# A change to a kernel

A Trainium2 kernel in raw Bass. Each change is traced through the code before it is run; then its result is given, and at the end why.

## The inputs

From the reference program:

~~~python
D_MODEL = 2048
BATCH = 1
SEQ = 256
DEPTH = 1
GRID_W = 64
CTX_LEN = 256
F32 = jnp.float32
N_BRANCH = 4
RMS_EPS = 1e-6
CONV_DIM = 512
CONV_WIDTH = 31
LN_EPS = 1e-5
SSD_HEADS = 12
SSD_HEAD_DIM = 64
SSD_DIM = SSD_HEADS * SSD_HEAD_DIM
SSD_GROUPS = 4
SSD_STATE = 128
SSD_CONV = 5
SSD_CHUNK = 128
SSD_XBC = SSD_DIM + 2 * SSD_GROUPS * SSD_STATE
SSD_IN = SSD_DIM + SSD_XBC + 2 * SSD_HEADS
FOURIER_GROUPS = 4
FOURIER_GROUP_DIM = 128
FOURIER_DIM = FOURIER_GROUPS * FOURIER_GROUP_DIM
RWKV_HEADS = 8
RWKV_HEAD_DIM = 64
RWKV_DIM = RWKV_HEADS * RWKV_HEAD_DIM
DECAY_LORA = 64
ICL_LORA = 64
GATE_LORA = 128
GN_EPS = 64e-5
RWKV_IN = 3 * RWKV_DIM + 2 * DECAY_LORA + ICL_LORA + GATE_LORA
RWKV_OFFSETS = [RWKV_DIM, 2 * RWKV_DIM, 3 * RWKV_DIM, 3 * RWKV_DIM + DECAY_LORA, 3 * RWKV_DIM + 2 * DECAY_LORA, 3 * RWKV_DIM + 2 * DECAY_LORA + ICL_LORA]
REC_IN = SSD_IN + RWKV_IN
IN_DIM = REC_IN + 2 * CONV_DIM + FOURIER_DIM + N_BRANCH * D_MODEL
D_FF = 4 * D_MODEL
def setup_inputs(seed=0):
    out = dict(first_inputs(seed))
    for name, value in second_inputs(seed + 1).items():
        if name != "x":
            out[name + "_2"] = value
    return out
def setup_inputs(seed=0):
    import zlib
    import numpy as np
    out = dict(_drawn_inputs(seed))
    spreads = {}
    factors = {'rwkv_k_k': 3.94,
     'b_ada_2': 8.0,
     'g_mix_2': 7.969,
     'b_f_2': 3.07,
     'pool_scale_2': 8.0,
     'lru_conv_b_2': 200.0,
     'lru_wa_2': 6.148,
     'lru_ba_2': 200.0,
     'lru_bi_2': 200.0,
     'lru_lambda_2': 2.819,
     'g_ffn_2': 7.356,
     'ffn_conv_b_2': 53.02}
    for name, (base, spread) in spreads.items():
        noise = np.random.default_rng([zlib.crc32(name.encode()), seed]).standard_normal(out[name].shape)
        drawn = base * np.exp(spread * noise) if base else spread * noise
        out[name] = __import__('jax').numpy.asarray(drawn.astype(out[name].dtype))
    for name, factor in factors.items():
        out[name] = (out[name] * factor).astype(out[name].dtype)
    return out
~~~

## The kernel

This version passes the check below. Parts that the changes do not touch are left out, as marked.

~~~python
from contextlib import ExitStack
import numpy as np
import concourse.bass as bass
from concourse import mybir
ALU = mybir.AluOpType
ACT = mybir.ActivationFunctionType
AX = mybir.AxisListType
F32 = mybir.dt.float32
F32R = mybir.dt.float32r
P = 128
D = 2048
T = 256
KT = D // P
# ... lines 14 to 21 left out
RW_H, RW_N, RW_DIM = 8, 64, 512
RW_C = 64
LORA, GATE_LORA = 64, 128
RW_IN = 3 * RW_DIM + 3 * LORA + GATE_LORA
# ... lines 26 to 43 left out
SLOTS = 4
G_SLOTS = 2
UNIT = KT * P
# ... lines 47 to 72 left out
SMALLS, SMALL_N = offsets([("w_aldt", KT * 88), ("w2", RW_DIM), ("a2", RW_DIM), ("g2", RW_DIM)])
SMALLS2, SMALL2_N = offsets([("wf", KT * 32), ("pool_w", 4 * P), ("lru_wa", 4 * P), ("lru_wi", 4 * P)])
def shape_constants():
# ... lines 76 to 102 left out
    both = np.stack([np.cos(w), -np.sin(w)])
# ... lines 104 to 112 left out
        self.eng, self.sem, self.n = eng, sem, 0
# ... lines 114 to 119 left out
class Banks:
    def __init__(self, full, free):
        self.full, self.free, self.used = full, free, [0] * len(full)
    def take(self, bank, n=1):
        first = self.used[bank]
        self.used[bank] += n
        return bank, first
def branch_kernel(nc, x_t, ctx_t, vecs, consts, smalls, smalls2, c_rows, mod_u, mod_r, ada_r, conv_u, ssd_u, rw_u, gate_u, bo_u, wo_u,
                  mlp_u, in2_u, out2_u, ffn_u, down2_u, out_t):
    ctx = ExitStack()
    with ctx:
        def sb(name, shape):
            return ctx.enter_context(nc.sbuf_tensor(name, shape, F32))
        def sem(name):
            return ctx.enter_context(nc.semaphore(name))
# ... lines 135 to 144 left out
        rows_buf, c_row = rows4[:, 0:G_SLOTS, :], rows4[:, G_SLOTS:, :]
# ... lines 146 to 151 left out
        WORK = (nc.sbuf_bytes_remaining // 4) // 8 * 8 - 8
        work, work_parts = sb_and_parts("work", [P, WORK])
        ps = ctx.enter_context(nc.psum_tensor("ps", [P, 8, 512], F32))
# ... lines 155 to 162 left out
        def w(at, n, **kw):
            v = work[:, at:at + n]
            assert at + n <= WORK, (at, n, WORK)
            if kw:
                names = list(kw)
                v = v.rearrange("p (" + " ".join(names) + " z) -> p " + " ".join(names) + " z", **kw)
            return v
# ... lines 170 to 175 left out
        w_ready = [sem(f"w_ready{s}") for s in range(SLOTS)]
        w_used = sem("w_used")
        bk = Banks([sem(f"bank_full{b}") for b in range(8)], [sem(f"bank_free{b}") for b in range(8)])
# ... lines 179 to 185 left out
        def emptied(use, ins):
            ins.then_inc(bk.free[use[0]], 1)
        def evacuated(eng, use):
            eng.wait_ge(bk.free[use[0]], use[1] + 1)
        def acquire(pe, use, it=None, k=0):
            if it is not None:
                pe.wait_ge(bk.free[use[0]], it * k + use[1])
            elif use[1] > 0:
                pe.wait_ge(bk.free[use[0]], use[1])
        def unit_done(eng, u, it=0, k=0):
            eng.wait_ge(w_used, u + 1 + (it * k if k else 0))
        units = [0]
        def segment(n):
            at = units[0]
            units[0] += n
            return at
        def slot(n):
            return ring[:, n % SLOTS, :]
        def fetch(sp, src, at, n, size=UNIT):
            def one(j, it, wait):
                u = at + j
                if wait:
                    sp.wait_ge(w_used, u - SLOTS + 1 + (4 * it if it is not None else 0))
                i = j if it is None else j + 4 * it
                sp.dma_start(slot(u)[:, 0:size], src[i][:, 0:size]).then_inc(w_ready[u % SLOTS], 16)
            first = 0
            if at < SLOTS:
                for j in range(SLOTS):
                    one(j, None, False)
                first = SLOTS
            if n - first >= 8:
                rounds = (n - first) // 4
                with sp.Fori(0, rounds) as it:
                    for j in range(4):
                        one(first + j, it, True)
                first += 4 * rounds
            for j in range(first, n):
                one(j, None, True)
        def unit_ready(pe, u, it=0):
            pe.wait_ge(w_ready[u % SLOTS], 16 * (u // SLOTS + 1) + 16 * it)
        def wtile(u, kt):
            return slot(u)[:, kt * P:(kt + 1) * P]
# ... lines 228 to 243 left out
        def mod_block(pe, b):
            use = block_use(b)
            acquire(pe, use)
            for q in range(4):
# ... lines 248 to 252 left out
                mm.then_inc(w_used, 1)
# ... lines 254 to 265 left out
        def fetch_rows(pool, src, first, n):
            with pool.Fori(0, n // G_SLOTS) as it:
                for j in range(G_SLOTS):
                    pool.wait_ge(row_free, it * G_SLOTS + (first + j + 1))
                    pool.dma_start(rows_buf[:, j, :], src[it * G_SLOTS + j]).then_inc(rows_ready[j], 16)
        def column(dve, dst, bias, row, tile, k, it=None, step=0):
            j = tile % G_SLOTS
            off = it * step if it is not None else 0
            dve.wait_ge(rows_ready[j], off * 16 // G_SLOTS + 16 * (tile // G_SLOTS + 1) if it is None else
# ... lines 275 to 285 left out
        class Mod:
            def sync(sp):
                fetch(sp, mod_u, seg_mod0, 32)
            def scalar(act, own):
# ... lines 290 to 294 left out
                act.activation(csT[:, :, :].rearrange("p k c -> p (k c)"), vec("c"), ACT.Sigmoid).then_inc(c_sig, 1)
            def vector(dve, own):
                dve.sem_inc(row_free, G_SLOTS)
                dve.sem_inc(col_done, G_SLOTS)
# ... lines 299 to 318 left out
        class Norm0:
            def scalar(act, own):
# ... lines 321 to 339 left out
                act.activation(rows_buf[:, :, :], c_row[:, :, :], ACT.Sigmoid).then_inc(c_row_sig, 1)
# ... lines 341 to 351 left out
            def vector(dve, own):
# ... lines 353 to 355 left out
                for b in range(BLOCKS):
# ... lines 357 to 362 left out
                    if b >= BLOCKS // 2:
                        dve.sem_inc(mods0, 1)
# ... lines 365 to 374 left out
                dve.tensor_tensor(c_row[:, :, :], c_row[:, :, :], rows_buf[:, :, :], ALU.mult).then_inc(c_row_silu, 1)
        def shift_block(act, b):
            act.wait_ge(mods0, b + 1 - BLOCKS // 2)
            act.wait_ge(h_scaled, 8 * (b - BLOCKS // 2 + 1))
            for c in range(2):
# ... lines 380 to 386 stand in the diff
                    acquire(pe, uses[o], it, k)
# ... lines 388 to 393 stand in the diff
            return hT[:, kt, :]
        def pair(b):
            return [ps[:, b, 0:T], ps[:, b, T:]]
        seg_cf = segment(12)
        cf_use = [bk.take(n % 2) for n in range(6)]
# ... lines 399 to 423 left out
        class ConvFft:
            def sync(sp):
                fetch(sp, conv_u, seg_cf, 12)
            def tensor(pe, own):
# ... lines 428 to 437 left out
                for g in range(FT):
# ... lines 439 to 442 left out
                    for i in range(2):
                        for l in range(TT):
                            at = (i * TT + l) * T
                            mm = pe.matmul(ps[:, b, g % 2 * T:(g % 2 + 1) * T], z1[:, g, l, i * P:(i + 1) * P],
# ... lines 447 to 452 stand in the diff
                acquire(pe, use)
                for t in range(CT):
                    mm = pe.matmul(ps[:, 7, 0:T], kc("ones"), src[:, t, :], start=t == 0, stop=t == CT - 1)
                mm.then_inc(bk.full[7], 1)
            def scalar(act, own):
                for n in range(6):
                    unit_done(act, seg_cf + 2 * n + 1)
                    i = n % 2 * 2
                    dst, f = ((sgT, ACT.Sigmoid), (valT, ACT.Copy), (ufT, ACT.Copy))[n // 2]
# ... lines 462 to 537 left out
        seg_ssd = segment(20)
        ssd_uses = [[bk.take(n % 2)] for n in range(3)] + [[bk.take(0), bk.take(1)] for _ in range(5)] + \
# ... lines 540 to 543 left out
        pad_zero, pad_in, conv5, silu5, a_ready, sp_abs, sp_e, sp_u, sp_ln, dt_done = (sem(n) for n in (
# ... lines 545 to 550 left out
        class SsdIn:
            def sync(sp):
                fetch(sp, ssd_u, seg_ssd, 20)
# ... lines 554 to 556 left out
            def tensor(pe, own):
# ... lines 558 to 562 left out
                mm.then_inc(bk.full[3], 1)
# ... lines 564 to 570 stand in the diff
                        for a in range(NT):
# ... lines 572 to 579 stand in the diff
                    at = a * 2 * H2
                    pe.matmul(ps[:, 4, at:at + SSD_H], kc("upto"), a_s[:, a, 0:SSD_H], start=True, stop=True)
# ... lines 582 to 587 stand in the diff
                    for g in range(SSD_G):
# ... lines 589 to 598 left out
            def scalar(act, own):
# ... lines 600 to 609 left out
                for n in range(3, 10):
                    unit_done(act, seg_ssd + 2 * n + 1)
                    for o in range(2):
                        t = 2 * (n - 3) + o
                        r = t % 2
                        if t == 0:
                            act.wait_ge(pad_zero, 1)
# ... lines 617 to 650 left out
            def vector(dve, own):
# ... lines 652 to 661 left out
                dve.sem_inc(pad_zero, 1)
# ... lines 663 to 715 left out
        use_st = [[(bk.take(3 + 2 * d), bk.take(4 + 2 * d)) for d in range(2)] for _ in range(3)]
        use_l, use_y, use_off, use_yt = {}, {}, {}, {}
        for a in range(TT):
            for q in range(3):
                for d in range(2):
                    use_l[a, q, d] = bk.take((7, 3)[d])
            use_y[a] = (bk.take(4), bk.take(5))
            for d in range(2):
                use_off[a, d] = (bk.take(6), bk.take(7))
            use_yt[a] = (bk.take(3), bk.take(4))
        use_ssdvar = bk.take(5)
        xdd_ready, st_ready, m_ready, y_ready, yz_ready, ysq, ssd_ready = (sem(n) for n in (
# ... lines 728 to 738 stand in the diff
                            acquire(pe, use)
# ... lines 740 to 743 left out
                for a in range(TT):
                    for q in range(3):
                        for d in range(2):
# ... lines 747 to 750 left out
                            for h in range(4):
                                col = d * SSD_H + 4 * q + h
# ... lines 753 to 758 stand in the diff
                        if h % 8 == 0:
                            acquire(pe, use_y[a][h // 8])
# ... lines 761 to 766 stand in the diff
                            use = use_off[a, d][h]
                            acquire(pe, use)
                            for g in range(2):
                                gg = 2 * h + g
# ... lines 771 to 776 stand in the diff
                        if n % 4 == 0:
                            acquire(pe, use)
# ... lines 779 to 784 stand in the diff
                    mm = pe.matmul(ps[:, 5, 0:T], kc("ones"), ssq[:, n, :], start=n == 0, stop=n == ST - 1)
                mm.then_inc(bk.full[5], 1)
            def scalar(act, own):
                act.wait_ge(exps_ready, 3)
                n = 0
                for a in range(TT):
                    for q in range(3):
                        for d in range(2):
# ... lines 793 to 796 left out
                            for h in range(4):
                                col = d * SSD_H + 4 * q + h
                                ins = act.activation(lq[:, d, h * P:(h + 1) * P], ps[:, use[0], h * P:(h + 1) * P], ACT.Exp,
# ... lines 800 to 809 stand in the diff
                own.settle()
                for n in use_tr:
                    evacuated(dve, n)
                for n in range(3):
# ... lines 814 to 821 left out
                    for d in range(2):
                        a = ORDER[d][n][0]
                        first = (0, 1)[d]
# ... lines 825 to 841 left out
                        dve.sem_inc(st_ready, 1)
                for a in range(TT):
# ... lines 844 to 882 left out
                    dve.sem_inc(y_ready, 1)
# ... lines 884 to 890 left out
                    dve.sem_inc(yz_ready, 1)
# ... lines 892 to 919 left out
        seg_rw = segment(14)
        rw_uses = [[bk.take(n % 2)] for n in range(2)] + [[bk.take(0), bk.take(1)] for _ in range(5)]
        rot = [0]
        def aux():
            rot[0] += 1
            return bk.take(3 + rot[0] % 5)
        use_vt = [aux() for _ in range(NT)]
        use_a = [aux() for _ in range(RT)]
        use_g = [aux() for _ in range(2)]
        use_kk = [aux() for _ in range(RT)]
        use_bonus = [aux() for _ in range(2)]
        rpad_zero, rpad_in, shifted, lora_ready, al_ready, gl_ready, kk_raw, kk_sq, kk_ready, rk_ready, prep_ready = (sem(n) for n in (
            "rpad_zero", "rpad_in", "shifted", "lora_ready", "al_ready", "gl_ready", "kk_raw", "kk_sq", "kk_ready", "rk_ready",
            "prep_ready"))
        R_TILES = 15
        def shift_dst(t):
            if t < RT:
# ... lines 937 to 940 left out
                return vT[:, t - 2 * RT, :]
# ... lines 942 to 948 stand in the diff
                    outs = [ps[:, 0, :], ps[:, 1, :]] if both else pair(n % 2)
                    gemm_pair(pe, seg_rw + 2 * n, both_rhs if both else main_rhs, outs, rw_uses[n])
                for a in range(NT):
                    pe.wait_ge(shifted, 3 * RT)
# ... lines 953 to 956 left out
                pe.wait_ge(al_ready, 1)
# ... lines 958 to 961 left out
                pe.wait_ge(gl_ready, 1)
# ... lines 963 to 969 left out
                fill(pe, 12)
                for j in range(RT):
                    pe.wait_ge(kk_sq, j + 1)
                    acquire(pe, use_kk[j])
                    pe.matmul(ps[:, use_kk[j][0], :], kc("blk"), sq_r[:, j % 2, :], start=True, stop=True).then_inc(bk.full[use_kk[j][0]], 1)
                fill(pe, 12)
                for j in range(RT):
# ... lines 977 to 979 left out
                    pe.wait_ge(rk_ready, j + 1)
                    mm = pe.matmul(ps[:, use[0], j % 2 * T:(j % 2 + 1) * T], kc("blk"), rk_t[:, j, :], start=True, stop=True)
                    if j % 2:
                        mm.then_inc(bk.full[use[0]], 1)
            def scalar(act, own):
                act.wait_ge(rpad_zero, 1)
                for t in range(R_TILES):
                    n, o = t // 2, t % 2
                    rows = P if t < 14 else LORA
                    pad = rpads[0:rows, t % 2]
                    if t >= 2:
                        act.wait_ge(shifted, t - 1)
                    if t < 14:
                        unit_done(act, seg_rw + 2 * n + 1)
# ... lines 994 to 999 left out
                    if ctx_too:
                        ins.then_inc(rpad_in, 1)
# ... lines 1002 to 1004 left out
                    else:
                        ins.then_inc(rpad_in, 1)
                act.wait_ge(shifted, 13)
                act.activation(lora_t, lora_t, ACT.Tanh).then_inc(lora_ready, 1)
                act.wait_ge(shifted, 14)
                act.activation(gl_r, gl_r, ACT.Sigmoid).then_inc(gl_ready, 1)
# ... lines 1011 to 1019 left out
                for j in range(RT):
                    act.wait_ge(kk_raw, j + 1)
                    if j >= 2:
                        full(act, use_kk[j - 2])
                    act.activation(sq_r[:, j % 2, :].rearrange("p (c t) -> p c t", c=2), kkT(j), ACT.Square).then_inc(kk_sq, 1)
                for j in range(RT):
                    full(act, use_kk[j])
                    if j == 1:
                        act.wait_ge(rk_ready, RT)
                    if j >= 2:
                        act.wait_ge(kk_ready, j - 1)
                    emptied(use_kk[j], act.activation((rt_r, t1_r)[j % 2], ps[:, use_kk[j][0], :], ACT.Sqrt, bias=eps(EPS_KK)))
            def vector(dve, own):
                dve.wait_ge(ssd_ready, ST)
                own.step(dve.memset(rpads.rearrange("p r c t -> p (r c t)"), 0.0))
                own.settle()
                dve.sem_inc(rpad_zero, 1)
                pads_in = 0
                for t in range(R_TILES):
                    n, o = t // 2, t % 2
                    rows = P if t < 14 else LORA
# ... lines 1041 to 1046 left out
                    if pads_in:
                        dve.wait_ge(rpad_in, pads_in)
# ... lines 1049 to 1054 left out
                    if t:
                        dve.wait_ge(shifted, t)
# ... lines 1057 to 1060 left out
                    dve.scalar_tensor_tensor(dst, tmp, vec("mu", t, t + 1)[0:rows], mid, ALU.mult, ALU.add).then_inc(shifted, 1)
                    first_columns(dve, 1 if n < 2 else 3 if n < 6 else 0)
                dve.wait_ge(shifted, R_TILES)
                dve.sem_inc(al_ready, 1)
                for j in range(RT):
                    own.step(dve.tensor_scalar(kkT(j), kT[:, j, :].rearrange("p (c t) -> p c t", c=2), vec("k_k", j, j + 1), None, ALU.mult))
                    own.settle()
                    dve.sem_inc(kk_raw, 1)
# ... lines 1069 to 1075 left out
                for j in range(RT):
                    dve.scalar_tensor_tensor(rk_t[:, j, :], rT[:, j, :], vec("r_k", j, j + 1), kT[:, j, 0:T], ALU.mult, ALU.mult).then_inc(rk_ready, 1)
                for j in range(RT):
# ... lines 1079 to 1082 left out
                    dve.tensor_tensor(kkT(j), kkT(j), rt.rearrange("p (c t) -> p c t", c=2), ALU.mult).then_inc(kk_ready, 1)
                    dve.wait_ge(kk_ready, j + 1)
# ... lines 1085 to 1091 left out
                dve.sem_inc(prep_ready, 1)
        CH = T // RW_C
        UN, UC = 4 * P, 4 * RW_C
        def d_mem(d):
# ... lines 1096 to 1099 left out
            free = WORK - SMALL_N + SMALLS["a2"][0]
# ... lines 1101 to 1104 left out
        assert G0 + 2304 + 2 * BIG_N <= WORK - SMALL_N + SMALLS["w2"][0]
# ... lines 1106 to 1147 stand in the diff
        rounds = []
# ... lines 1149 to 1199 left out
        def dir_cols(v, d):
# ... lines 1201 to 1212 stand in the diff
                def decays(r):
                    j, half = ROUNDS[r]
# ... lines 1215 to 1220 left out
                fill(pe, 24)
                pe.wait_ge(prep_ready, 1)
                for r, (j, half) in enumerate(ROUNDS):
# ... lines 1224 to 1226 left out
                    def products(uses, left, right):
                        for h in range(2):
                            acquire(pe, uses[h])
                        for i, (d, a) in enumerate(UNITS):
                            for odd in range(2):
                                for h in range(2):
                                    mm = pe.matmul(ps[hrows(odd), uses[h][0], blk(i)], MEM[d][0][left][hrows(h), chunk(a, odd)],
                                                   MEM[d][0][right][hrows(h), chunk(a, odd)], start=True, stop=True)
                                    if i == len(UNITS) - 1 and odd == 1:
                                        mm.then_inc(bk.full[uses[h][0]], 1)
# ... lines 1237 to 1243 left out
                    def half_squares(use, left, right, s, flip):
                        acquire(pe, use)
                        for i, (d, a) in enumerate(UNITS):
                            for odd in range(2):
                                rows = hrows(odd)
# ... lines 1249 to 1255 stand in the diff
                    products(u["m"], 0, 1)
                    for d in range(2):
# ... lines 1258 to 1260 left out
                        for a in range(TT):
# ... lines 1262 to 1268 stand in the diff
                            pe.wait_ge(rsem["q_ready"][h], 5 * r + n + 1)
                            if n == 0:
                                pe.wait_ge(rsem["t_init"][h], 2 * r + 2)
                            else:
# ... lines 1273 to 1286 stand in the diff
                        mm = pe.transpose(ps[:, use[0], blk4(i)], MEM[d][0][0][:, blk4(a)], kc("ident"))
# ... lines 1288 to 1360 left out
                    fill(pe, 3)
                    for odd in range(2):
# ... lines 1363 to 1369 stand in the diff
                            i = TT * d + c // 2
# ... lines 1371 to 1396 left out
            def scalar(act, own):
# ... lines 1398 to 1413 left out
                act.wait_ge(prep_ready, 1)
                for r, (j, half) in enumerate(ROUNDS):
                    u = rounds[r]
                    if r:
                        last = rounds[r - 1]
# ... lines 1419 to 1457 left out
            def vector(dve, own):
# ... lines 1459 to 1469 left out
                for r, (j, half) in enumerate(ROUNDS):
                    u = rounds[r]
                    if half:
                        for d in range(2):
                            own.step(dve.memset(MEM[d][2][:, 0, :], 0.0))
                            own.settle()
                            dve.sem_inc(rsem["s_zero"][d], 1)
# ... lines 1477 to 1643 left out
        seg_merge = segment(4 * PAIRS2)
# ... lines 1645 to 1665 left out
        def unit_high(u):
            if u >= MERGE_END:
                return w_high[:, u % SLOTS, :]
            if u % SLOTS == 2:
                return w_high[:, 2, :]
            if u % SLOTS == 3:
                return work_parts[:, H0:H0 + UNIT]
            i = u % SLOTS
            if u < seg_merge + SLOTS:
# ... lines 1675 to 1677 left out
        class Merge:
            def sync(sp):
                for p in range(PAIRS2):
                    for n in range(2):
# ... lines 1682 to 1688 stand in the diff
                    if p == 0:
                        keep_gate(sp, FILLS - 1)
                    if p:
                        sp.wait_ge(bk.full[6], use_bo[3][1] + p)
                    else:
                        for h in range(2):
                            full(sp, rounds[-1]["y"][h])
                    sp.dma_start(bo_buf.rearrange("p k n -> p (k n)"), bo_u[p]).then_inc(bo_ready, 16)
                    if p:
                        sp.wait_ge(merged, p)
                    else:
                        sp.wait_ge(fill_stored, 16 * FILLS)
                    for n, b in enumerate(KEPT):
                        sp.dma_start(gates[:, b, :], gate_kept[2 * p + n]).then_inc(kept_in, 16)
            def tensor(pe, own):
                fill(pe, 2 * FILLS * KT - fills_read[0])
                for p in range(PAIRS2):
                    for n in range(2):
                        use = gate_use(p, n)
                        acquire(pe, use)
                        for o in range(2):
                            u = merge_unit(p, n, o)
                            pe.wait_ge(w_split, u - SPLIT0 + 1)
                            for kt in range(KT):
                                if u == seg_merge and kt % 4 == 0:
                                    pe.wait_ge(h_split, kt // 4 + 1)
                                columns = slice(kt * P, (kt + 1) * P)
                                high, low = unit_high(u)[:, columns], ring_parts[:, u % SLOTS, columns]
# ... lines 1717 to 1720 left out
                            mm.then_inc(w_used, 1)
# ... lines 1722 to 1740 left out
            def scalar(act, own):
# ... lines 1742 to 1749 left out
                fill_gates(act, FILLS - 1, FILLS)
                for p in range(PAIRS2):
                    act.wait_ge(merged, p)
                    for n, b in enumerate(GATED):
                        for o in range(2):
                            u = merge_unit(p, n, o)
                            if u == seg_merge + 1:
# ... lines 1757 to 1759 left out
                        unit_done(act, merge_unit(p, n, 1))
                        emptied(gate_use(p, n), act.activation(gates[:, b, :], ps[:, n, :], ACT.Sigmoid))
                        if p == 0 and n == 0:
                            RwOut.scalar_out(act, own)
                            act.wait_ge(rw_ready, RT)
                            round_unit(act, seg_merge + 1 + AHEAD_ACT)
            def gpsimd(pool, own):
                pool.wait_ge(fill_stored, 16 * FILLS)
                pool.wait_ge(rw_ready, RT)
                fetch_rows(pool, ada_r, ADA0, MERGE_ROWS)
                pool.wait_ge(w_used, MERGE_END)
                pool.dma_start(xT[:, :, :], x_t).then_inc(x_again, 16)
            def vector(dve, own):
                RwOut.vector_sums(dve, own)
                rest_unit(dve, seg_merge)
                unit_done(dve, seg_merge - 1)
# ... lines 1776 to 1778 left out
                for n in range(1, AHEAD_DVE):
                    rest_unit(dve, seg_merge + n)
                RwOut.vector_scaled(dve, own)
                m_pairs = m_all.rearrange("p (j o) t -> p j o t", o=2)
                for p in range(PAIRS2):
# ... lines 1784 to 1839 left out
        class Rms:
# ... lines 1841 to 1848 left out
            def tensor(self, pe):
                acquire(pe, self.use)
                for kt in range(KT):
                    if kt % self.step == 0:
                        pe.wait_ge(nsq, self.first + kt // self.step + 1)
                    mm = pe.matmul(ps[:, self.use[0], 0:T], kc("ones"), self.squares[:, kt, :], start=kt == 0, stop=kt == KT - 1)
                mm.then_inc(bk.full[self.use[0]], 1)
            def scalar(self, act, squared=False):
                if not squared:
                    for n in range(NPAIR):
                        self.ready(act, n)
                        both = slice(2 * n, 2 * n + 2)
                        act.activation(self.squares[:, both, :], self.src[:, both, :], ACT.Square).then_inc(nsq, 1)
# ... lines 1862 to 1892 left out
        def round_unit(act, u, off=0, size=UNIT):
            act.wait_ge(w_ready[u % SLOTS], 16 * (u // SLOTS + 1) + off * (16 // SLOTS))
            act.activation(unit_high(u)[:, 0:size], slot(u)[:, 0:size], ACT.Copy).then_inc(hi_done, 1)
# ... lines 1896 to 1904 left out
        def unit_products(pe, u, use, x, off=0, it=None, k=0, kts=KT, split=None, ready=None):
            both, top, low_half = x
# ... lines 1907 to 1922 left out
            mm.then_inc(w_used, 1)
# ... lines 1924 to 1950 left out
        class Mix:
            def sync(sp):
                fetch(sp, wo_u, seg_wo, KT)
                sp.wait_ge(merged, PAIRS2)
                sp.dma_start(smallw2, smalls2).then_inc(smalls2_in, 16)
# ... lines 1956 to 1972 left out
            def vector(dve, own):
                dve.wait_ge(merged, PAIRS2)
# ... lines 1975 to 1999 left out
        class Mlp:
            def sync(sp):
                fetch(sp, mlp_u, seg_mlp, QUARTERS * 2 * KT)
# ... lines 2003 to 2023 left out
            def vector(dve, own):
# ... lines 2025 to 2027 left out
                dve.sem_inc(act_split, 2)
                dve.sem_inc(late_free, 1)
                dve.sem_inc(late_done, 1)
# ... lines 2031 to 2066 left out
            def sync(sp):
                fetch(sp, in2_u, seg_in2, 36)
# ... lines 2069 to 2397 left out
        class Ffn2:
            def sync(sp):
                fetch(sp, out2_u, seg_out2, KT)
                first = 0
                for n, tiles in enumerate(PARTS2):
                    fetch(sp, ffn_u[2 * first:2 * (first + tiles)], seg_ffn[n], 2 * tiles)
                    fetch(sp, down2_u[KT * n:KT * (n + 1)], seg_dn[n], KT, size=tiles * P)
                    first += tiles
                for n in range(0, KT, 4):
                    sp.wait_ge(out_done, n + 4)
                    sp.dma_start(out_t[:, n:n + 4, :], y3[:, n:n + 4, :]).then_inc(x_in, 16)
                sp.wait_ge(x_in, 32 + KT // 4 * 16)
# ... lines 2410 to 2427 left out
            def scalar(act, own):
# ... lines 2429 to 2435 left out
                first = 0
                for n, tiles in enumerate(PARTS2):
# ... lines 2438 to 2455 left out
                    act.wait_ge(gmul, first + tiles)
# ... lines 2457 to 2465 left out
            def vector(dve, own):
# ... lines 2467 to 2481 left out
                dve.sem_inc(gpad_zero, 1)
# ... lines 2483 to 2485 left out
                dve.sem_inc(gact, 2)
                dve.wait_ge(nadd, 3 * KT)
                own.settle()
                first = 0
                for n, tiles in enumerate(PARTS2):
                    def multiply(at, r):
                        dve.wait_ge(gsilu, at + 1)
                        dve.wait_ge(bk.free[1], at - first + (use_ffn[n][1][1] + 1))
# ... lines 2494 to 2537 left out
                    rest_hidden(first + tiles - 1, tiles - 1, 1)
# ... lines 2539 to 2541 left out
                    first += tiles
# ... lines 2543 to 2548 left out
        with nc.Block() as block:
            @block.sync
            def _(sp):
# ... lines 2552 to 2557 stand in the diff
                Mix.sync(sp)
# ... lines 2559 to 2562 left out
            def _(pe):
# ... lines 2564 to 2566 left out
                ConvFft.tensor(pe, own)
                SsdIn.tensor(pe, own)
                SsdScan.tensor(pe, own)
# ... lines 2570 to 2634 left out
def lay_out(i):
# ... lines 2636 to 2690 left out
    first = 0
# ... lines 2692 to 2694 left out
    return dict(
# ... lines 2696 to 2700 left out
        rw_u=by_units(np.concatenate([w_in[:, rw:rw + lo + 2 * LORA], w_in[:, rw + lo + 3 * LORA:rw + RW_IN]], 1)),
        gate_u=by_units(gates), bo_u=by_units(bo, 2 * P), wo_u=by_units(i["w_o"][0]), mlp_u=mlp,
# ... lines 2703 to 2715 left out
~~~

## The check

Each version is built for the chip and then run in the instruction-level simulator with its race detector on. The run must end, and the outputs must be finite and agree with the reference within bounds. A version can fail by a data race, a semaphore race, a deadlock, NaN or inf, wrong values, a read of memory that it has not written, or a refusal by the build. The simulator fills memory that was never written with NaN and refuses most reads of bytes that still belong to an earlier tile.

## Change 1, to the kernel above

~~~diff
--- before.py
+++ after.py
@@ -380,7 +380,7 @@
                 for kt in range(block_tile(b), block_tile(b) + 4):
                     act.activation(hT[:, kt, c * T:(c + 1) * T], hT[:, kt, c * T:(c + 1) * T], ACT.Identity,
                                    bias=modT[:, kt, c:c + 1]).then_inc(h_ready, 1)
-        def gemm_pair(pe, u, rhs, outs, uses, it=None, k=0, step=0):
+        def gemm_pair(pe, u, rhs, outs, uses, it=None, k=0, step=0, between=None):
             for o in range(2):
                 unit_ready(pe, u + o, it * (step // SLOTS) if it is not None else 0)
                 if o < len(uses):
@@ -388,6 +388,8 @@
                 for kt in range(KT):
                     mm = pe.matmul(outs[o], wtile(u + o, kt), rhs(kt), start=kt == 0, stop=kt == KT - 1)
                 mm.then_inc(w_used, 1)
+                if between is not None and o == 0:
+                    between(pe)
         def main_rhs(kt):
             return hT[:, kt, 0:T]
         def both_rhs(kt):
@@ -447,6 +449,8 @@
                                            kc("dft_l", at, at + T), start=i + l == 0, stop=i + l == TT)
                     if g % 2:
                         mm.then_inc(bk.full[b], 1)
+            def tensor_mean(pe):
+                ConvFft.tensor_norm(pe, 0)
             def tensor_norm(pe, n):
                 s, src, use = ((conv_steps, cacc, use_mu), (conv_sq, csq, use_var))[n]
                 pe.wait_ge(s, 1)
@@ -564,7 +568,8 @@
                 for n in range(10):
                     both = 3 <= n < 8
                     outs = [ps[:, 0, :], ps[:, 1, :]] if both else pair(ssd_uses[n][0][0])
-                    gemm_pair(pe, seg_ssd + 2 * n, both_rhs if both else main_rhs, outs, ssd_uses[n])
+                    gemm_pair(pe, seg_ssd + 2 * n, both_rhs if both else main_rhs, outs, ssd_uses[n],
+                              between=ConvFft.tensor_mean if n == 1 else None)
                     if n == 2:
                         evacuated(pe, use_al)
                         acquire(pe, use_dt)
@@ -572,8 +577,9 @@
                             mm = pe.matmul(ps[:, 4, a * H2:(a + 1) * H2], al_dt_raw[LORA:, a * P:(a + 1) * P],
                                            kc("ident", LORA, LORA + H2)[LORA:LORA + H2], start=True, stop=True)
                         mm.then_inc(bk.full[4], 1)
-                    if n < 2:
-                        ConvFft.tensor_norm(pe, n)
+                    if n == 1:
+                        ConvFft.tensor_norm(pe, 1)
+                fill(pe, 16)
                 pe.wait_ge(a_ready, 1)
                 acquire(pe, use_cs)
                 for a in range(NT):
@@ -582,6 +588,7 @@
                     pe.matmul(ps[:, 4, at + SSD_H:at + H2], kc("from"), a_s[:, a, SSD_H:], start=True, stop=True)
                     mm = pe.matmul(ps[:, 4, at + H2:at + 2 * H2], kc("ones"), a_s[:, a, :], start=True, stop=True)
                 mm.then_inc(bk.full[4], 1)
+                fill(pe, 17)
                 pe.wait_ge(silu5, XT_TILES)
                 for a in range(TT):
                     acquire(pe, use_cb[a])
@@ -728,11 +735,64 @@
             "xdd_ready", "st_ready", "m_ready", "y_ready", "yz_ready", "ysq", "ssd_ready"))
         srt = w(E0, T)
         ssq = w(S0 + 5632, ST * T, a=ST)
+        PAIRS2 = KT // 2
+        FILLS, SSD_FILLS = 2 * PAIRS2, 3
+        FILL_PREP, FILL_ROUND, FILL_EARLY = 48, 44, 31
+        seg_ssd_fill = segment(2 * SSD_FILLS)
+        use_fill = [bk.take(k) for k in range(SSD_FILLS)]
+        fill_gate, fill_stored = sem("fill_gate"), sem("fill_stored")
+        gate_kept = nc.dram_tensor("gate_kept", (FILLS, P, 2 * T), F32, kind="Internal").ap()
+        fills_read = [0]
+        def stages(k):
+            return 2 if k < SSD_FILLS else 4
+        def stage(k):
+            if k < SSD_FILLS:
+                return w(WORK - SMALL_N + k % 2 * 2 * T, 2 * T)
+            i = (k - SSD_FILLS) % 4
+            return rows_buf[:, 0, i * 2 * T:(i + 1) * 2 * T]
+        def fill_unit(k, o):
+            return seg_ssd_fill + 2 * k + o if k < SSD_FILLS else seg_fill + 2 * (k - SSD_FILLS) + o
+        def fetch_fill(sp, k):
+            for o in range(2):
+                u = fill_unit(k, o)
+                sp.wait_ge(w_used, u - SLOTS + 1)
+                sp.dma_start(slot(u), gate_u[2 * k + o]).then_inc(w_ready[u % SLOTS], 16)
+        def fill(pe, n):
+            for i in range(fills_read[0], fills_read[0] + n):
+                k, o, kt = i // (2 * KT), i // KT % 2, i % KT
+                u = fill_unit(k, o)
+                if kt == 0:
+                    unit_ready(pe, u)
+                    if o == 0:
+                        acquire(pe, use_fill[k])
+                mm = pe.matmul(ps[:, use_fill[k][0], o * T:(o + 1) * T], wtile(u, kt), main_rhs(kt), start=kt == 0, stop=kt == KT - 1)
+                if kt == KT - 1:
+                    mm.then_inc(w_used, 1)
+            fills_read[0] += n
+        def fills_by(r):
+            return min(FILLS - 1, SSD_FILLS + (FILL_PREP + FILL_ROUND * r + FILL_EARLY) // (2 * KT)) if r >= 0 else SSD_FILLS
+        def fill_gates(act, first, last):
+            for k in range(first, last):
+                unit_done(act, fill_unit(k, 1))
+                before = k - stages(k)
+                if before >= (0 if k < SSD_FILLS else SSD_FILLS):
+                    act.wait_ge(fill_stored, 16 * (before + 1))
+                emptied(use_fill[k], act.activation(stage(k), ps[:, use_fill[k][0], :], ACT.Sigmoid))
+                evacuated(act, use_fill[k])
+                act.sem_inc(fill_gate, 1)
+        def keep_gate(sp, k):
+            sp.wait_ge(fill_gate, k + 1)
+            sp.dma_start(gate_kept[k], stage(k)).then_inc(fill_stored, 16)
         class SsdScan:
+            def sync(sp):
+                for k in range(SSD_FILLS):
+                    fetch_fill(sp, k)
+                keep_gate(sp, 0)
             def tensor(pe, own):
                 for n in range(3):
                     for d in range(2):
                         a = ORDER[d][n][0]
+                        fill(pe, 3)
                         pe.wait_ge(xdd_ready, 2 * n + d + 1)
                         for h in range(2):
                             use = use_st[n][d][h]
@@ -753,6 +813,7 @@
                                 mm = pe.matmul(ps[:, use[0], h * P:(h + 1) * P], a_s[:, a, col:col + 1].to_broadcast([P, P]),
                                                kc(("upto", "from")[d]), start=False, stop=h == 3)
                             mm.then_inc(bk.full[use[0]], 1)
+                        fill(pe, 3)
                     for h in range(SSD_H):
                         pe.wait_ge(m_ready, a * SSD_H + h + 1)
                         b, at = 4 + h // 8, h % 8 * SSD_P
@@ -761,6 +822,7 @@
                         mm = pe.matmul(ps[:, b, at:at + SSD_P], mh[:, h, :], xs_tok[:, a, h * SSD_P:(h + 1) * SSD_P], start=True, stop=True)
                         if h in (7, SSD_H - 1):
                             mm.then_inc(bk.full[b], 1)
+                    fill(pe, 4)
                     for d in range(2):
                         pe.wait_ge(st_ready, 6)
                         for h in range(2):
@@ -771,6 +833,7 @@
                                 mm = pe.matmul(ps[:, use[0], g * 192:(g + 1) * 192], cT[:, gg, a * P:(a + 1) * P],
                                                st_s[:, d, a, gg * 192:(gg + 1) * 192], start=True, stop=True)
                             mm.then_inc(bk.full[use[0]], 1)
+                    fill(pe, 6 + a)
                     pe.wait_ge(y_ready, a + 1)
                     for n in range(ST):
                         use = use_yt[a][n // 4]
@@ -779,6 +842,7 @@
                         mm = pe.transpose(ps[:, use[0], n % 4 * P:(n % 4 + 1) * P], y_s[:, n * P:(n + 1) * P], kc("ident"))
                         if n in (3, ST - 1):
                             mm.then_inc(bk.full[use[0]], 1)
+                fill(pe, 2 * KT * SSD_FILLS - fills_read[0])
                 pe.wait_ge(ysq, 1)
                 acquire(pe, use_ssdvar)
                 for n in range(ST):
@@ -800,10 +864,12 @@
                                                      bias=ncs_s[:, a, col:col + 1])
                             emptied(use, ins)
                             n += 1
+                    fill_gates(act, a, a + 1)
                 act.wait_ge(yz_ready, 2)
                 act.activation(flat(ssq), flat(zT), ACT.Square).then_inc(ysq, 1)
                 full(act, use_ssdvar)
                 emptied(use_ssdvar, act.activation(srt, ps[:, 5, 0:T], ACT.Sqrt, bias=eps(EPS_RMS), scale=1.0 / SSD_DIM))
+                fill_gates(act, SSD_FILLS - 1, SSD_FILLS)
             def vector(dve, own):
                 dve.wait_ge(exps_ready, 4)
                 own.step(dve.tensor_tensor(wdec_s, wdec_s, dt_s, ALU.mult))
@@ -942,7 +1008,10 @@
             return (lora_t, gl_r, al_raw)[t - 3 * RT]
         class RwIn:
             def sync(sp):
-                fetch(sp, rw_u, seg_rw, 14)
+                fetch(sp, rw_u[0:4], seg_rw, 4)
+                for k in range(1, SSD_FILLS):
+                    keep_gate(sp, k)
+                fetch(sp, rw_u[4:14], seg_rw + 4, 10)
             def tensor(pe, own):
                 for n in range(7):
                     both = n >= 2
@@ -1106,42 +1175,8 @@
         MEM = [d_mem(d) for d in range(2)]
         BIG = [[w(G0 + 2304 + h * BIG_N + at, UN if n in (0, 4) else UC) for n, at in enumerate(BIG_AT)] for h in range(2)]
         ROUNDS = [(j, half) for j in range(RT) for half in (1, 0)]
-        PAIRS2 = KT // 2
-        FILLS = 2 * PAIRS2
-        FILL_PREP, FILL_ROUND, FILL_EARLY = 48, 56, 44
-        seg_fill = segment(2 * FILLS)
-        use_fill = [bk.take((k + 2) % 3) for k in range(FILLS)]
-        fill_gate, fill_stored = sem("fill_gate"), sem("fill_stored")
-        STAGES = 4
-        gate_kept = nc.dram_tensor("gate_kept", (FILLS, P, 2 * T), F32, kind="Internal").ap()
-        fills_read = [0]
-        def stage(k):
-            return rows_buf[:, 0, k % STAGES * 2 * T:(k % STAGES + 1) * 2 * T]
-        def fill(pe, n):
-            for i in range(fills_read[0], min(fills_read[0] + n, FILLS * 2 * KT)):
-                k, o, kt = i // (2 * KT), i // KT % 2, i % KT
-                u = seg_fill + 2 * k + o
-                if kt == 0:
-                    unit_ready(pe, u)
-                    if o == 0:
-                        acquire(pe, use_fill[k])
-                mm = pe.matmul(ps[:, use_fill[k][0], o * T:(o + 1) * T], wtile(u, kt), main_rhs(kt), start=kt == 0, stop=kt == KT - 1)
-                if kt == KT - 1:
-                    mm.then_inc(w_used, 1)
-            fills_read[0] += n
-        def fills_by(r):
-            return min(FILLS - 1, (FILL_PREP + FILL_ROUND * r + FILL_EARLY) // (2 * KT)) if r >= 0 else 0
-        def fill_gates(act, first, last):
-            for k in range(first, last):
-                unit_done(act, seg_fill + 2 * k + 1)
-                if k >= STAGES:
-                    act.wait_ge(fill_stored, 16 * (k - STAGES + 1))
-                emptied(use_fill[k], act.activation(stage(k), ps[:, use_fill[k][0], :], ACT.Sigmoid))
-                evacuated(act, use_fill[k])
-                act.sem_inc(fill_gate, 1)
-        def keep_gate(sp, k):
-            sp.wait_ge(fill_gate, k + 1)
-            sp.dma_start(gate_kept[k], stage(k)).then_inc(fill_stored, 16)
+        seg_fill = segment(2 * (FILLS - SSD_FILLS))
+        use_fill += [bk.take((k + 2) % 3) for k in range(FILLS - SSD_FILLS)]
         rsem = {n: [sem(f"{n}{d}") for d in range(2)] for n in ("dec_sum", "dec_exp", "w_exp", "abkr", "r_ready", "t_init", "q_ready", "s_zero")}
         def dec_mem(n, d):
             return c_row[:, 0, (2 * n + d) * T:(2 * n + d + 1) * T]
@@ -1201,12 +1236,9 @@
             return v[:, d * TT * RW_C:(d + 1) * TT * RW_C]
         class RwScan:
             def sync(sp):
-                for k in range(FILLS):
-                    for o in range(2):
-                        u = seg_fill + 2 * k + o
-                        sp.wait_ge(w_used, u - SLOTS + 1)
-                        sp.dma_start(slot(u), gate_u[u - seg_fill]).then_inc(w_ready[u % SLOTS], 16)
-                    if k >= 3:
+                for k in range(SSD_FILLS, FILLS):
+                    fetch_fill(sp, k)
+                    if k >= SSD_FILLS + 3:
                         keep_gate(sp, k - 3)
             def tensor(pe, own):
                 pe.wait_ge(lora_ready, 1)
@@ -1249,7 +1281,7 @@
                                 mm = pe.matmul(half_blocks(ps[rows, use[0], blk(i)], s, d != flip), left[rows, blk(i)],
                                                half_blocks(right[rows, blk(i)], s, d != flip), start=True, stop=True)
                         mm.then_inc(bk.full[use[0]], 1)
-                    fill(pe, 9)
+                    fill(pe, 7)
                     for d in range(2):
                         pe.wait_ge(rsem["abkr"][d], r + 1)
                     products(u["mt"], 1, 0)
@@ -1262,7 +1294,7 @@
                             pe.transpose(ps[:, use[0], blk4(a)], B[:, blk4(a)], kc("ident"))
                             mm = pe.transpose(ps[:, use[0], blk4(2 + a)], Kd[:, blk4(a)], kc("ident"))
                         mm.then_inc(bk.full[use[0]], 1)
-                    fill(pe, 5)
+                    fill(pe, 4)
                     for n, (x, tx, xt) in enumerate(u["lev"]):
                         for h in range(2):
                             MT, Tm, Tt, X, Q = BIG[h]
@@ -1273,14 +1305,14 @@
                                 evacuated(pe, u["lev"][n - 1][1][h])
                                 evacuated(pe, u["lev"][n - 1][2][h])
                             squares(x[h], Q, Tm)
-                        fill(pe, 3)
+                        fill(pe, 2)
                         for h in range(2):
                             MT, Tm, Tt, X, Q = BIG[h]
                             evacuated(pe, x[h])
                             if tx[h] is not None:
                                 half_squares(tx[h], Tt, X, LEVELS[n + 1], 0)
                             half_squares(xt[h], X, Tt, LEVELS[n + 1], 1)
-                        fill(pe, 3)
+                        fill(pe, 2)
                     use = u["at"]
                     acquire(pe, use)
                     for i, (d, a) in enumerate(UNITS):
@@ -1363,7 +1395,7 @@
                         evacuated(pe, u["du"][odd])
                     for n in range(len(u["s"])):
                         if 0 < n < 3:
-                            fill(pe, 3 - n)
+                            fill(pe, 2)
                         for d in range(2):
                             st = MEM[d][2]
                             c = chunks(d)[n]
@@ -1682,7 +1714,7 @@
                         for o in range(2):
                             u = merge_unit(p, n, o)
                             sp.wait_ge(w_used, u - SLOTS + 1)
-                            sp.dma_start(slot(u), gate_u[u - seg_fill]).then_inc(w_ready[u % SLOTS], 16)
+                            sp.dma_start(slot(u), gate_u[2 * FILLS + u - seg_merge]).then_inc(w_ready[u % SLOTS], 16)
                         if p == 0 and n == 0:
                             keep_gate(sp, FILLS - 3)
                             keep_gate(sp, FILLS - 2)
@@ -2552,6 +2584,7 @@
                 Mod.sync(sp)
                 ConvFft.sync(sp)
                 SsdIn.sync(sp)
+                SsdScan.sync(sp)
                 RwIn.sync(sp)
                 RwScan.sync(sp)
                 Merge.sync(sp)
~~~

### Trace

1. Hunks in order.
 - `gemm_pair` gains `between`, called after unit `o == 0`. `ConvFft.tensor_mean` wraps `tensor_norm(pe, 0)` on bank 7. The SSD gemm calls it in the middle of `n == 1`, and `tensor_norm(pe, 1)` follows `n == 1`.
 - `fill(pe, 16)` and `fill(pe, 17)` enter `SsdIn.tensor`.
 - The fill helpers move up, with `seg_ssd_fill = segment(6)`, `use_fill` on banks 0, 1, 2, and two new stages at `WORK - SMALL_N`.
 - `SsdScan.sync` is new. `SsdScan.tensor` gets fills and `SsdScan.scalar` gets `fill_gates`.
 - `RwIn.sync` splits its fetch around `keep_gate(1)` and `keep_gate(2)`.
 - `seg_fill` shrinks to 26 units, and `use_fill` is extended with banks 2, 0, 1, and so on.
 - `RwScan.sync` starts at k = 3, and the RwScan fill counts shrink.
 - The Merge index into `gate_u` changes, and `SsdScan.sync(sp)` joins the sync block.

2. `between`. Can the mean break an open accumulation? Unit 2 ends with `stop=kt == KT - 1` before the call, and the mean writes bank 7, not bank 1. Unit 3 starts its own group in the other half of bank 1, after the first half has stopped. `use_mu` still precedes `use_var` on the queue. The call goes through the class as a plain function with one argument, which matches.

3. Names. `SsdIn.tensor` calls `fill`, defined further down, but the classes run inside `nc.Block()` after every definition. `seg_fill` in `fill_unit` is resolved the same way, and `use_fill +=` extends the same list in the same scope.

4. Units and ring. Segments run 20 (ssd), 6 (ssd fill), 14 (rw), 26 (fill). The sum of 66 equals the old 20 + 14 + 32, so units after the last fill keep their numbers and slots. With S = `seg_ssd_fill`, sync issues S..S+5, then `seg_rw` = S+6 and up; PE consumes in that order. `fetch(sp, rw_u[4:14], seg_rw + 4, 10)` runs two Fori rounds of four, with indices 0..7, then 8 and 9. `fetch(sp, rw_u[0:4], ...)` takes the plain loop. In Merge, `2 * FILLS + u - seg_merge` starts at 32, just past the 32 fill units.

5. Fill counts. SsdIn gives 33. The first scan loop gives 6 × 3, reaching 51. The next `fill(pe, 3)` sits at the `q` level, so a = 0 adds 9 + 4 + 6, reaching 70, and a = 1 adds 9 + 4 + 7, reaching 90. The remainder call adds 6, reaching 96 = 2·16·3. RwScan prep is 12 + 12 + 24 = 48. The printed edits remove 2 + 1 + 5·2 and add 1 per round, a net 12, and 56 − 12 = 44. Then 96 + 48 + 8·44 = 496, and Merge takes the last 16. The removed `min` is not needed.

6. Does the sync queue block? `fetch_fill(2)` for S+5 waits `w_used` ≥ S+2, which is fill 0 finished, at index 31 inside `fill(pe, 17)`. `keep_gate(0)` waits for ScalarE's gate after a = 0; that gate needs only fill 0. Rw units up to S+9 wait `w_used` ≥ S+6, all SSD fills. `keep_gate(2)` waits the end of `SsdScan.scalar`, whose `fill_gates(2)` waits `fill_stored` ≥ 16, from `keep_gate(0)`, issued earlier. No cycle shows here.

7. Does ScalarE block PE? `fill_gates(act, 1, 2)` after a = 1 needs fill 1, whose last index 63 is in a = 0's `fill(pe, 4)`. PE reaches that before any dependence on the later gate. Fill 2 begins at index 64 on bank 2 and finishes before `ysq` is awaited.

8. RwScan schedule. `fills_by(r)` is 5, 6, 8, 9, 10, 12, 13, 15. `FILL_EARLY` 31 = 7 + 4 + 20 matches the shrunken calls, as 44 = 9 + 5 + 30 did before. Fill 6 (relative index 96, round 1) needs fill 3 emptied, done in round 0. Fill 9 (192, round 3) needs 6, and `fills_by(2)` is 8. Fill 15 (384, round 7) needs 12, and `fills_by(6)` is 13. Fill 12 is fetched after `keep_gate(8)`, needing gate 9, and `fills_by(4)` is 10. Act's k = 7 waits for 64, i.e. four stores, and `keep_gate(3)` follows fetch 6. These close.

9. Bank order. Fills 0 and 1 follow `ssd_uses` and precede `rw_uses` on banks 0 and 1, both in `take` order and on PE. Could `use_tr` or `use_cb`, taken earlier, lie on banks 0 to 2 and run after the fills? That would hang `acquire`. Their takes are among left-out lines; the printed scan banks are 3 to 7. Nothing printed shows a conflict.

10. Stage bytes. `stage` takes 2 × 512 words at `WORK - SMALL_N`; `w_aldt` has 16·88 = 1408, so `w2` is untouched. Any PE read of `w_aldt` among the left-out lines of `SsdIn.tensor` precedes the fill on PE; matmuls complete in program order, and `unit_done(act, fill_unit(k, 1))` waits on the later fill. Stage 2 reuses stage 0 after `fill_stored` ≥ 16.

11. Are stages 1 and 2 read out before the area is reused? The assert lets `BIG` run up to `w2`, so it may cover these bytes, and no printed wait asks for `fill_stored` ≥ 48 before round 0. The Trainium skill's DMA page says completion is not FIFO per issuing engine, which leaves a hardware hazard. The passing kernel, though, already waits `fill_stored` ≥ 16·(k − 3) on one shared semaphore with later stores in flight, so the check evidently takes same-queue completions in order. Under that model rw units 4 to 13, fetched after both stores, order the stores through `w_ready`, PE and `shifted`. `BIG`'s exact offsets are left out, so an overlap is not established.

12. Operands. Sigmoid from PSUM to SBUF is legal on ScalarE, and the stores go SBUF to DRAM. `hT` is still live, since RwIn reads it later.

13. Forecast: counts, units and waits agree, and no printed line fails. The riskiest new access is the store of stages 1 and 2 from the old `w_aldt` area; it rests on the later `fetch(sp, rw_u[4:14], ...)` on the same queue. Next is a hang, should a hidden SSD use sit on banks 0 to 2. A pass is the likelier result.

Verdict before the run: it passes the check (chance of passing: 73 in 100).

### Result

The version failed with a semaphore race.

~~~text
SemaphoreRace: Activation (I-12768) waits for semaphore $166 fill_stored >= 16, which can be met by SP (I-210) (incremented it to 16) and also by SP (I-220) (incremented it to 32): on hardware the wait may pass after either.
~~~

## Trying a fix

Activation's wait for `fill_stored >= 16` is the one in `fill_gates` for k = 2: `stages(2)` is 2, so `before` is 0. It counts the store of gate 0, SP I-210. I-220, which brings the count to 32, is the store of gate 1: `keep_gate(1)` follows `keep_gate(0)` after only the four units `rw_u[0:4]`. It waits for `fill_gate` >= 2, raised before the gate 2 wait, so it is ordered neither after that wait nor after I-210's increment; the queue alone does not order their completions. The change's two-stage reuse with the new `RwIn.sync` stores sets this off. Each store must wait for all earlier ones; doing so in `keep_gate` also covers RwScan and Merge. The units after `keep_gate(2)` also need 48 before stage bytes are reused.

~~~diff
--- before.py
+++ after.py
@@ -782,4 +782,6 @@
                 act.sem_inc(fill_gate, 1)
         def keep_gate(sp, k):
+            if k:
+                sp.wait_ge(fill_stored, 16 * k)
             sp.wait_ge(fill_gate, k + 1)
             sp.dma_start(gate_kept[k], stage(k)).then_inc(fill_stored, 16)
@@ -1012,4 +1014,5 @@
                 for k in range(1, SSD_FILLS):
                     keep_gate(sp, k)
+                sp.wait_ge(fill_stored, 16 * SSD_FILLS)
                 fetch(sp, rw_u[4:14], seg_rw + 4, 10)
             def tensor(pe, own):
~~~

Store k now starts only after 16·k has arrived, so every uncounted increment follows the counted ones, for k = 2 and for the later four-stage waits. The new SP waits count only stores already issued, and gate 2 needs no unit from `rw_u[4:14]`, so no cycle appears. Remaining risk: the first fault may hide another, such as a bank order or an overlap in left-out lines. A pass is likelier. Chance of passing: 80 in 100.

The patched version passed the check.

The run confirms the ordering under the check; the patched version was not run on a chip. The patch cures the fault, but orders more than it needs: "Each store must wait for all earlier ones" is too strong, since the reported race needs only store 1's increment to be ordered after store 0's, or after the wait. Overlap between successive stores is given up. No run tested the wait for 48 alone, and "also need 48" rests on an overlap in left-out lines. Even with that overlap, once a unit of `rw_u[4:14]` has landed, the stores queued before it have finished reading in every ring that both use, so the wait for 48 may not be needed.

## Why change 1 failed

An increment that a wait does not count is safe if ordered after the wait or after the increments that it counts; here store 1's was neither. The Trainium skill's DMA page gives the reason: DMAs in flight on one semaphore can fill the count with early engine completions from both. On a chip the Sigmoid for k = 2 could overwrite stage 0 while store 0 still reads it. Before the change, fill k was fetched behind store k − 4 and used before the wait.

The trace in hindsight. Step 10 closed on the faulty wait: "Stage 2 reuses stage 0 after `fill_stored` ≥ 16". It assumed that 16 identifies store 0. Step 6 read the same wait only for deadlock.

Step 11 named the shared-semaphore hazard, then dismissed it because the passing kernel has "later stores in flight". There, `RwScan.sync` issued store k − 4 before fetching fill k, and `unit_done(act, seg_fill + 2 * k + 1)` preceded the wait, so a transfer behind that store had landed. Within one ring, a later packet's write comes after an earlier packet's read. That may be why the check accepted it. That it "takes same-queue completions in order" is false: the message names two increments that SP issued. In `SsdScan.sync` all three `fetch_fill` calls precede `keep_gate(0)`, so `unit_done` for k = 2 says nothing of store 0. Listing every increment possible before that wait would have shown two. Step 13's "no printed line fails" is false for the same reason: the wait and both stores are printed.

Step 11's overlap with `BIG` was left open. The patched version keeps the stage area and waits for all three SSD stores before fetching `rw_u[4:14]`; whether `BIG` reaches those bytes is not printed.

To carry over. When stores that share a completion semaphore are rescheduled or given fewer staging slots, list for each wait every DMA whose increment can already be in flight. Where a count alone is to mean one particular store, every increment that it does not count must be ordered after the wait or after the counted increments. Apart from the count, a transfer queued behind the store in the same rings, and known to have landed before the wait, shows that the store has read its bytes.
